# Two modulated transformer layers with mixed attention, gated mixing and feed-forward

A Trainium2 kernel in raw Bass, and a series of changes to it. Each change is traced through the code, then its result is given.

The kernel runs two layers over two 128-row inputs, and every dense weight is streamed in pieces through four-slot rings. `sp` loads a piece, `act` makes its high half in `whi`, `dve` makes the low half, and `pe` multiplies both; `lo_ready` hands a piece to `pe` and `w_used` returns its slot. Modulation vectors pass through a second ring, `mraw`: those in `MOD_PE` are multiplied on `pe` between dense pieces, and those in `MOD_DVE` are accumulated on `dve` and then reduced on `pe`. `Plan` counts in advance how often each PSUM bank is used, so that `free` and `read` can wait for the right value of `freed[b]`. Layer 0's `w_in` is handled by `start()` in four quarters of the contraction, and `read_part` adds the quarters into `z`.

## The inputs

The reference program's inputs, by name, type and shape:

~~~text
x_prompt: float32 [1, 128, 2048]
x_sample: float32 [1, 128, 2048]
cache_a_k: float32 [1, 2, 6, 128, 128]
cache_a_v: float32 [1, 2, 6, 128, 128]
cache_b_k: float32 [1, 2, 2, 128, 128]
cache_b_v: float32 [1, 2, 2, 128, 128]
c: float32 [1, 2048]
c_ctx: float32 [2048]
mod_w: float32 [2, 2048, 12288]
mod_b: float32 [2, 12288]
norm_mix_pre: float32 [2, 2048]
norm_mix_post: float32 [2, 2048]
norm_ffn_pre: float32 [2, 2048]
norm_ffn_post: float32 [2, 2048]
w_in: float32 [2, 2048, 4608]
w_out: float32 [2, 2048, 2048]
rpb_a: float32 [2, 6, 15, 31]
sink_b: float32 [2, 2, 3]
gmlp_ln_g: float32 [2, 512]
gmlp_ln_b: float32 [2, 512]
gmlp_w: float32 [2, 4, 128, 128]
gmlp_b: float32 [2, 4, 128]
w_gate: float32 [2, 2048, 5632]
w_up: float32 [2, 2048, 5632]
w_down: float32 [2, 5632, 2048]
~~~

## The kernel

This version passes the check below. Parts that the changes do not touch are left out, as marked.

~~~python
from contextlib import ExitStack
import numpy as np
import concourse.bass as bass
from concourse import mybir
F32 = mybir.dt.float32
F32R = mybir.dt.float32r
ALU = mybir.AluOpType
ACT = mybir.ActivationFunctionType
AX_X = mybir.AxisListType.X
P = 128
D = 2048
KD = D // P
DEPTH = 2
CH = 512
ND = D // CH
NH = 6
KVB = 2
GC = 4
W_IN = 4608
W_INC = W_IN // CH
Q_A, K_A, V_A, Q_B, K_B, V_B, U_C, V_C = 0, 768, 1536, 2304, 3072, 3328, 3584, 4096
FF = 5632
FFC = FF // CH
GROUPS = [(0, 4), (4, 4), (8, 3)]
NMODC = 6 * D // CH
SCALE = float(P) ** -0.5
EPS = 1e-6
NEG = -1e30
GRID = 64
KB = 2
UNIT = KD // KB
RING = 4
LEFT = 2
LEAD = 4
IN_ONE = {1: range(0, 4), 5: range(4, 8)}
IN_FIRST, IN_SECOND = {3: range(0, 4)}, {3: range(4, 8)}
LOAD_ONE = {0: [0], 1: [1], 2: [2], 3: [3], 4: [4], 5: [5], 6: [6], 7: [7]}
LOAD_FIRST, LOAD_SECOND = ({0: [j], 2: [j + 1], 4: [j + 2], 6: [j + 3]} for j in (0, 4))
MOD_INIT = 2 * ND
MOD_WIN = W_INC // 2
MOD_OUT = ND // 2
MOD_PE = [2, 3, 4, 9, 10]
MOD_DVE = [5, 6, 7, 8, 11]
MPIECES = 2 * KD
FFN_PIECE = [104, 472]
DVE_SPAN = 252
def dve_piece_at(v, i):
    if v == 11:
        return FFN_PIECE[1] + 8 + 5 * i // 2
    return FFN_PIECE[0] + 7 + DVE_SPAN * (MPIECES * MOD_DVE.index(v) + i) // (4 * MPIECES - 1)
def dve_reduce_at(v):
    return dve_piece_at(v, MPIECES - 1)
DVE_PIECES = {dve_piece_at(v, i): (v, i) for v in MOD_DVE for i in range(MPIECES)}
MOD_FETCH = {g - 3: e for g, e in DVE_PIECES.items()}
MOD_REDUCE = {dve_reduce_at(v): v for v in MOD_DVE}
MOD_TAIL = {dve_reduce_at(v) + 2: v for v in MOD_DVE}
MOD_ROW = {dve_reduce_at(v) + 3: v for v in MOD_DVE}
MOD_COLS = {dve_reduce_at(v) + 9: v for v in MOD_DVE}
def dve_op(v, i, s=0):
    return (MOD_DVE.index(v) * MPIECES + i) * 2 + s
def ring_piece(m=None, j=0, v=None, i=0):
    if v is None:
        return m * UNIT + j + MPIECES * sum(d < vector_of(m) for d in MOD_DVE)
    return MOD_INIT * UNIT + MPIECES * (v - 2) + i
def vector_of(m):
    return 0 if m < MOD_INIT else MOD_PE[(m - MOD_INIT) // ND]
GELU_BEFORE = [("turn_ck", 1), ("turn", 1, 1)]
BANKS = ["A0", "A1", "B0", "B1", "M", "X0", "X1", "T"]
def attention_steps():
    def mods(*parts):
        return [(f"mod_{p}",) for p in parts]
    s = mods("first") + [("turn", 0, b) for b in range(5)] + mods("second")
    s += [("score", 0), ("gate",), ("turn_ws",), ("turn_ck", 0), ("turn_ck", 1)] + mods("tail", "first")
    s += [("score", 1)] + [("turn", 1, b) for b in range(3)] + [("soft", 0)] + mods("second")
    s += [("norm_v", 0), ("turn", 1, 3), ("turn", 1, 4), ("value", 0), ("soft", 1)] + mods("tail", "first")
    s += [("score", 2), ("norm_v", 1)] + mods("second") + [("value", 1)] + mods("tail", "first")
    s += [("score", 3), ("soft", 2), ("gate_c", 0), ("gate_c", 1)] + mods("second")
    s += [("value", 2), ("soft", 3), ("turn_c", 0), ("turn_c", 1)] + mods("tail", "first")
    s += [("value", 3)] + mods("second", "tail")
    return s
def mod_ends(m):
    return m < MOD_INIT or m % ND == ND - 1
def mod_tail_of(m):
    return m if m < MOD_INIT else vector_tail(vector_of(m))
def vector_tail(v):
    return MOD_INIT + v - 2
QUARTER = 2 * W_INC
def start_piece(q):
    n, r = divmod(q, QUARTER)
    return n, r // 2, 2 * n + r % 2
START_MOD = {QUARTER * n + r: (2 * n + 2 + i // 2, range(4 * (i % 2), 4 * (i % 2) + 4))
             for n in range(ND - 1) for i, r in enumerate((1, 4, 7, 10))}
START_MOD.update({QUARTER * 2 + 13: (MOD_INIT, range(0, 4)), QUARTER * 2 + 16: (MOD_INIT, range(4, 8))})
START_MOD.update({QUARTER * 3 + r: (MOD_INIT + 1 + i // 2, range(4 * (i % 2), 4 * (i % 2) + 4))
                  for i, r in enumerate((1, 4, 7, 10, 13, 16))})
START_FETCH = {g + 3 + h: (m, js[2 * h:2 * h + 2]) for g, (m, js) in START_MOD.items() for h in range(2)}
def start_chunk(m):
    return (m % 2) * ND + m // 2
def score_banks(n):
    return [range(0, 4), range(4, 6)] if n < 2 else [range(0, 2), range(2, 4), range(4, 6)]
class Plan:
    def __init__(self):
        self.unit, self.mod, self.use = 0, 0, dict.fromkeys(BANKS, 0)
        self.fills, self.fill = dict.fromkeys(BANKS, 0), {}
        self.at = {}
        self.turn_bank = 0
        self.acc_bank = 0
        self.mark(("init",))
        self.take("X0")
        self.mods(MOD_INIT)
        for l in range(DEPTH):
            self.pre(l, 0)
            self.mark((l, "win"))
            self.unit += W_INC
            self.mods(0 if l else MOD_WIN)
            self.takes(["A0", "A1"], (W_INC + 1) // 2 if l else ND * W_INC // 2)
            self.takes(["B0", "B1"], W_INC // 2 if l else ND * W_INC // 2)
            self.mark((l, "att"))
            self.attention(l)
            self.mark((l, "out"))
            self.unit += ND
            self.takes(["A0", "A1", "B0", "B1"], ND // 2)
            self.mods(MOD_OUT + 1)
            self.pre(l, 1)
            for g, (_, n) in enumerate(GROUPS):
                self.mark((l, "up", g))
                self.unit += 2 * n
                self.takes(["A0", "A1", "B0", "B1", "X0", "X1"], n)
                if g == 1:
                    self.gate(l, 1)
                self.mark((l, "down", g))
                self.unit += n if n < 4 else ND
                self.takes(["A0", "A1", "B0", "B1"], ND // 2)
    def mark(self, key):
        self.at[key] = (self.unit, self.mod, dict(self.use))
    def mods(self, n):
        self.mod += n
        self.takes(["M", "T"], n)
    def takes(self, banks, n):
        for b in banks:
            self.use[b] += n
            if b in ("X0", "X1", "T"):
                self.fills[b] += n
# ... lines 144 to 148 left out
    def turn(self):
        self.turn_bank ^= 1
        return self.take(("X0", "X1")[self.turn_bank])
    def acc(self):
        self.acc_bank = (self.acc_bank + 1) % 4
        return self.take(BANKS[self.acc_bank])
    def pre(self, l, which):
        self.mark((l, "pre", which))
        self.at[(l, "pre_uses", which)] = [[self.take(f"X{s}") for s in range(2)] for _ in range(KD // 4)]
    def gate(self, l, which):
        self.at[(l, "gate_use", which)] = self.take("X1")
    def attention(self, l):
        uses = []
        for step in attention_steps():
            mine = self.mod
            banks = []
            if step[0] in ("turn", "turn_ck", "turn_ws", "turn_c"):
                banks = [self.turn()]
            elif step[0] == "score":
                banks = [self.acc() for _ in score_banks(step[1])]
            elif step[0] == "value":
                banks = [self.turn() for _ in range(2 if step[1] < 2 else 3)] + [self.acc() for _ in range(2)]
            elif step[0] == "gate_c":
                banks = [self.acc()]
            elif step[0] == "gate":
                self.gate(l, 0)
            elif step[0] == "mod_first":
                self.mods(1)
            uses.append((step, banks, mine if step[0] == "mod_first" else mine - 1))
        self.at[(l, "attention")] = uses
def build_program(nc, a):
    plan = Plan()
    TOTAL = plan.unit * UNIT
    xin = [a["x_prompt"][0], a["x_sample"][0]]
    xout = [a["out_0"][0], a["out_1"][0]]
    def four(ap):
        return ap.rearrange("p (t c) -> p t c", t=4)
    with ExitStack() as ctx:
        def sem(name):
            return ctx.enter_context(nc.semaphore(name))
        def sb(name, shape, dt=F32, at=ctx):
            return at.enter_context(nc.sbuf_tensor(name, shape, dt))
        bank = {b: ctx.enter_context(nc.psum_tensor(f"bank_{b}", [P, CH], F32)) for b in BANKS}
# ... lines 192 to 259 left out
        PADW = 2 * GRID - 1
        rpb_pad = nc.dram_tensor("rpb_pad", [DEPTH * NH * 3, PADW], F32, kind="Internal").ap()
        rpb_rows = nc.dram_tensor("rpb_rows", [GRID, DEPTH * NH * 3, PADW], F32, kind="Internal").ap()
        gate_rows = nc.dram_tensor("gate_rows", [DEPTH * 2, 2 * KD, P], F32, kind="Internal").ap()
# ... lines 264 to 321 left out
        def mraw_ready(engine, q):
            engine.wait_ge(mraw_landed[q % RING], 16 * (q // RING + 1))
        def xt_count(l, which):
            return 16 * l + 8 * (which + 1)
# ... lines 326 to 328 left out
        def vec_count(l, which):
            return 2 * l + which + ND
        N_CONST = 13
        N_ATT = 12
        block = ctx.enter_context(nc.Block())
        @block.sync
        def _(sp):
            def mod_room(q):
                q -= RING
                if q < 0:
                    return
                for v in MOD_DVE:
                    i = q - ring_piece(v=v)
                    if 0 <= i < MPIECES:
                        return sp.wait_ge(acc_step, dve_op(v, i, 1) + 1)
                sp.wait_ge(mod_used, q - MPIECES * sum(ring_piece(v=v) <= q for v in MOD_DVE) + 1)
            def mod_piece(q, lv, k, n):
                src = a["mod_w"][lv, k * P:(k + 1) * P, n:n + KB * CH].rearrange("p (t n) -> p t n", n=CH)
# ... lines 347 to 356 left out
            def chunk(u, w, row0, col, pieces=UNIT, ph=0):
                for j in range(pieces):
                    piece(u, ph + j, w[row0 + j * KB * P:row0 + (j + 1) * KB * P, bass.ds(col, CH)])
            def mod_chunk(m, l, js=range(UNIT), col=None):
                for j in js:
                    q = ring_piece(m, j)
                    if m < MOD_INIT:
                        src = a["mod_w"][l, j * KB * P:(j + 1) * KB * P, col * CH:(col + 1) * CH]
                        mod_room(q)
                        sp.dma_start(mraw[:, q % RING], src.rearrange("(t p) n -> p t n", p=P)).then_inc(
                            mraw_landed[q % RING], 16)
                    else:
                        lv, v = divmod(vector_of(m), 6)
                        mod_piece(q, lv, ND * (m % ND) + j // 2, v * D + j % 2 * KB * CH)
            def both(u, w, col, m=0, l=0, behind={}, js=range(UNIT)):
                for j in js:
                    piece(u, j, w[j * KB * P:(j + 1) * KB * P, bass.ds(col, CH)])
                    if j in behind:
                        mod_chunk(m, l, behind[j])
            def first_unit(u, w, col):
                both(u, w, col, js=range(LEAD))
            def both_rest(u, w, col, m, l):
                for j in range(LEAD):
                    mod_chunk(m, l, LOAD_FIRST.get(j, []))
                both(u, w, col, m, l, LOAD_FIRST, range(LEAD, UNIT))
            def start_load(q):
                _, c, j = start_piece(q)
                piece(0, q, a["w_in"][0, j * KB * P:(j + 1) * KB * P, c * CH:(c + 1) * CH])
            for m in range(2):
                mod_chunk(m, 0, range(0, 4), start_chunk(m))
                if m == 0:
                    for q in range(LEAD):
                        start_load(q)
                mod_chunk(m, 0, range(4, 8), start_chunk(m))
            for q in range(LEAD, ND * QUARTER):
                start_load(q)
                if q in START_FETCH:
                    m, js = START_FETCH[q]
                    mod_chunk(m, 0, js, start_chunk(m))
            for q in range(ND * QUARTER, ND * QUARTER + LEAD + 1):
                if q in START_FETCH:
                    m, js = START_FETCH[q]
                    mod_chunk(m, 0, js)
            for l in range(DEPTH):
                if l:
                    u, _, _ = plan.at[(l, "win")]
                    w = a["w_in"][l]
                    both(u, w, 0, js=range(LEAD, UNIT))
                    for i in range(1, W_INC):
                        both(i + u, w, i * CH)
                u, m, _ = plan.at[(l, "out")]
                w = a["w_out"][l]
                first_unit(u, w, 0)
                for step, _, m_att in plan.at[(l, "attention")]:
                    if step[0] == "mod_first":
                        mod_chunk(m_att, l)
                both_rest(u, w, 0, m, l)
                both(u + 1, w, CH, m, l, LOAD_SECOND)
                for i in range(1, ND // 2):
                    both(i * 2 + u, w, i * 2 * CH, i + m, l, LOAD_FIRST)
                    both(i * 2 + (u + 1), w, i * 2 * CH + CH, i + m, l, LOAD_SECOND)
                first_unit(plan.at[(l, "up", 0)][0], a["w_gate"][l], 0)
                mod_chunk(m + MOD_OUT, l)
                for g, (c0, n) in enumerate(GROUPS):
                    u, _, _ = plan.at[(l, "up", g)]
                    both(u, a["w_gate"][l], c0 * CH, js=range(0 if g else LEAD, UNIT))
                    for i in range(0, n - 1):
                        chunk(i * 2 + (u + 1), a["w_up"][l], 0, i * CH + c0 * CH)
                        chunk(i * 2 + (u + 2), a["w_gate"][l], 0, i * CH + (c0 + 1) * CH)
                    chunk(u + 2 * n - 1, a["w_up"][l], 0, (c0 + n - 1) * CH)
                    u, m, _ = plan.at[(l, "down", g)]
# ... lines 428 to 433 left out
                if l + 1 < DEPTH:
                    first_unit(plan.at[(l + 1, "win")][0], a["w_in"][l + 1], 0)
            sp.wait_ge(kv_stored, 16 * 4 * DEPTH)
            for n in range(ND):
# ... lines 438 to 443 left out
        def _(pool):
# ... lines 445 to 449 left out
            def load(dst, src, s):
                pool.dma_start(dst, src).then_inc(s, 16)
# ... lines 452 to 486 left out
            for l in range(DEPTH):
                n_rstd += 1
                power(ms[:], rstd[:], ms_ready, n_rstd, rstd_ready)
                pool.wait_ge(xt_ready, xt_count(l, 0))
                pool.wait_ge(w_used, (plan.at[(l, "win")][0] + 4) * UNIT)
                load(ck[:, 0:NH, :], a["cache_a_k"][0, l].rearrange("h k d -> k h d"), att_loaded)
                load(ck[:, NH:, :], a["cache_b_k"][0, l].rearrange("h k d -> k h d"), att_loaded)
# ... lines 494 to 542 left out
        def _(pe):
            def free(b, i):
                pe.wait_ge(freed[b], i + 1)
            def read(b, i):
                pe.wait_ge(freed[b], i + 2)
            def dense(u, pair, i, hi, lo, nk=KD, ph=0, ready=None, m=None, behind={}):
                free(pair + "0", i)
                free(pair + "1", i)
                for j in range(nk // KB):
                    pe.wait_ge(lo_ready, u * UNIT + (ph + j + 1))
                    slot = (ph + j) % RING
                    for kb in range(KB):
                        k = j * KB + kb
                        if ready:
                            ready(k)
                        mm = products(pair, k, hi, lo, slot, kb, nk)
                    mm.then_inc(w_used, 1)
                    if j in behind:
                        mod(m, behind[j])
                    dve_vector(u * UNIT + ph + j)
            def dve_vector(g):
                if g in MOD_REDUCE:
                    v = MOD_REDUCE[g]
                    pe.wait_ge(acc_step, dve_op(v, MPIECES))
                    for s in range(2):
                        for c in range(ND):
# ... lines 569 to 571 left out
                if g in MOD_TAIL:
                    vector_turn(vector_tail(MOD_TAIL[g]), rsel4)
            def products(pair, k, hi, lo, slot, kb, nk=KD, first=0, last=None):
                for s in range(2):
                    t = slice(s * P, (s + 1) * P)
# ... lines 577 to 581 left out
            def start():
                for m in range(2):
                    mod(m)
                    mod_tail(m)
                turn_x(0, 0, 0)
                use = plan.at[(0, "win")][2]
                for q in range(ND * QUARTER):
                    n, c, j = start_piece(q)
                    r = q % QUARTER
                    e = W_INC * n + c
                    pair = "AB"[e % 2]
                    if r % 2 == 0:
                        for s in range(2):
                            free(f"{pair}{s}", use[f"{pair}{s}"] + e // 2)
                    if r == 0:
                        pe.wait_ge(xt_ready, 2 * (n + 1))
                    pe.wait_ge(lo_ready, q + 1)
                    for kb in range(KB):
                        mm = products(pair, j * KB + kb, xt_hi, xt_lo, q % RING, kb, first=4 * n, last=4 * n + 3)
                    mm.then_inc(w_used, 1)
                    if q in START_MOD:
                        mod(*START_MOD[q])
                    if n + 1 < ND and r == 6:
                        mod_tail(2 * n + 2)
                    if n + 1 < ND and r == 12:
                        mod_tail(2 * n + 3)
                        turn_x(0, 0, n + 1)
                mod_tail(MOD_INIT + ND - 1)
            def mod(m, js=range(UNIT)):
                if m >= MOD_INIT:
                    return mod_quarter(m, js)
                for j in js:
# ... lines 614 to 619 left out
                    mm.then_inc(mod_used, 1)
            def mod_quarter(m, js):
                for j in js[::2]:
                    for i in (j, j + 1):
                        mraw_ready(pe, ring_piece(m, i))
                    k = ND * (m % ND) + j // 2
                    for c in range(ND):
                        mm = pe.matmul(bank["M"][32 * c:32 * c + 32, :], cond[:, 2 * k:2 * k + 32],
                                       mraw[:, ring_piece(m, j + c // 2) % RING, c % 2, :], start=(k == 0), stop=(k == KD - 1))
                        if c % 2:
                            mm.then_inc(mod_used, 1)
            def mod_tail(m):
                if not mod_ends(m):
                    return
                if m == MOD_INIT + ND - 1:
                    pe.wait_ge(rsel4_ready, 1)
                    pe.wait_ge(ones_ready, 1)
                vector_turn(mod_tail_of(m), rsel if m < MOD_INIT else rsel4)
# ... lines 638 to 654 left out
            def pre(l, which):
                def ready(k):
                    if k in (1, 3):
                        turn_x(l, which, 2 + k // 2)
                    if k % 4 == 0:
                        pe.wait_ge(xt_ready, xt_count(l, which) - 8 + 2 * (k // 4 + 1))
                turn_x(l, which, 0)
                turn_x(l, which, 1)
                return ready
# ... lines 664 to 734 left out
                        b, i = banks[0]
                        free(b, i)
                        for g in range(GC):
                            mm = pe.matmul(bank[b][:, g * P:(g + 1) * P], wst[:, g, :],
                                           z[:, s, V_C + g * P:V_C + (g + 1) * P], start=True, stop=True)
                        mm.then_inc(filled[b], 1)
                    elif kind == "turn_c":
                        s = step[1]
                        read(*got[("gate_c", s)][0])
                        turn(*banks[0], [z[:, s, U_C + g * P:U_C + (g + 1) * P] for g in range(GC)])
                    if banks:
                        got[step] = banks
                return got
            pe.wait_ge(const_loaded, 16 * N_CONST)
            pe.wait_ge(freed["X0"], 1)
            for t in range(4):
                mm = pe.transpose(bank["X0"][:, t * P:(t + 1) * P], vrows[:, t, :], ident[:])
            mm.then_inc(filled["X0"], 1)
            pe.wait_ge(cond_ready, 1)
            start()
            for l in range(DEPTH):
                u, _, use = plan.at[(l, "win")]
                def pair(i, ready=None):
                    dense(i * 2 + u, "A", i + use["A0"], xt_hi, xt_lo, ready=ready)
                    dense(i * 2 + (u + 1), "B", i + use["B0"], xt_hi, xt_lo)
                if l:
                    pair(0, pre(l, 0))
                    for i in range(1, W_INC // 2):
                        pair(i)
                    dense(u + W_INC - 1, "A", use["A0"] + W_INC // 2, xt_hi, xt_lo)
                got = attention(l)
                u, m, use = plan.at[(l, "out")]
                for step, banks in got.items():
                    if step[0] in ("value", "turn_c"):
                        for b, i in banks[-2:]:
                            read(b, i)
                for i in range(0, ND // 2):
                    dense(i * 2 + u, "A", i + use["A0"], xt_hi, xt_lo, m=i + m, behind=IN_FIRST)
                    dense(i * 2 + (u + 1), "B", i + use["B0"], xt_hi, xt_lo, m=i + m, behind=IN_SECOND)
                    mod_tail(i + m)
                mod(m + MOD_OUT)
                mod_tail(m + MOD_OUT)
                ready = pre(l, 1)
                for g, (c0, n) in enumerate(GROUPS):
                    u, _, use = plan.at[(l, "up", g)]
                    def turn_hidden(i):
                        for s in range(2):
                            read(f"B{s}", i + use[f"B{s}"])
                            turn(f"X{s}", i + use[f"X{s}"], [hid[:, s, t * P:(t + 1) * P] for t in range(4)])
                    dense(u, "A", use["A0"], xt_hi, xt_lo, ready=None if g else ready)
                    for i in range(0, n - 1):
                        dense(i * 2 + (u + 1), "B", i + use["B0"], xt_hi, xt_lo)
                        dense(i * 2 + (u + 2), "A", i + (use["A0"] + 1), xt_hi, xt_lo)
                        turn_hidden(i)
                    dense(u + 2 * n - 1, "B", use["B0"] + n - 1, xt_hi, xt_lo)
                    def hidden_first(k):
                        if k == KB:
# ... lines 792 to 800 left out
                    for i in range(ND):
                        p = "AB"[i % 2]
                        dense(u, p, use2[p + "0"] + i // 2, ht_hi, ht_lo, nk=4 * n, ph=2 * n * i,
                              ready=hidden_ready if i else hidden_first)
        def ahead(split, u, ph=0, pieces=UNIT, between=None, leave=0):
            for j in range(pieces - leave):
                split(u, ph + LEAD + j)
                if between and j == pieces - 1 - max(leave, 1):
                    between()
        def left_over(split, u, ph=0, pieces=UNIT, part=None):
            for j in range(LEFT) if part is None else [part]:
                split(u, ph + LEAD + pieces - LEFT + j)
        def past_end(u, ph):
            return isinstance(u, int) and u * UNIT + ph >= TOTAL
        @block.scalar
        def _(act):
            n_sq = [0]
            n_hi = [0]
            def split(u, ph):
# ... lines 820 to 824 left out
                act.copy(whi[:, ph % RING], raw[:, ph % RING]).then_inc(hi_ready, 1)
                if u * UNIT + ph in MOD_ROW:
                    v = MOD_ROW[u * UNIT + ph]
                    act.wait_ge(acc_read, MOD_DVE.index(v) + 1)
                    row(vector_tail(v))
            def fill_of(b, i):
                act.wait_ge(filled[b], plan.fill.get((b, i), i + 1) if isinstance(i, int) else i + 1)
# ... lines 832 to 836 left out
            def high(dst, src):
                n_hi[0] += 1
                act.copy(dst, src).then_inc(hi_x, 1)
            def mod_row(i):
                if not mod_ends(i):
                    return
                act.wait_ge(mod_used, i * UNIT + UNIT)
                row(mod_tail_of(i))
# ... lines 845 to 848 left out
            def squares(l, which, m=None):
                for n in range(ND):
                    if m and n == ND - 1:
                        mod_row(m)
                    for s in range(2):
                        if l or which:
                            act.wait_ge(x_new, 16 * l - 8 * (1 - which) + 2 * n + s + 1)
                        square(x[:, s, n * CH:(n + 1) * CH], ssx[:, s, n:n + 1])
# ... lines 857 to 870 left out
            def pre(l, which, m=None):
                squares(l, which, m)
                act.wait_ge(vec_ready, vec_count(l, which))
                for b in range(ND):
                    pre_part(l, which, b)
            def start():
                for m in range(2):
                    mod_row(m)
                act.wait_ge(vec_ready, 1)
                pre_part(0, 0, 0)
                for q in range(ND * QUARTER):
                    n, r = divmod(q, QUARTER)
                    split(0, q + LEAD)
                    if n + 1 < ND and r in (5, 11):
                        mod_row(2 * n + 2 + (r == 11))
                    if n + 1 < ND and r == 13:
                        act.wait_ge(vec_ready, n + 2)
                        pre_part(0, 0, n + 1)
                mod_row(MOD_INIT + ND - 1)
            def attention(l):
                z_complete(act, l)
                for step, banks, m in plan.at[(l, "attention")]:
                    kind = step[0]
                    if step in GELU_BEFORE:
                        s = GELU_BEFORE.index(step)
                        act.activation(z[:, s, U_C:W_IN], z[:, s, U_C:W_IN], ACT.Gelu_apprx_tanh).then_inc(gelu_ready, 1)
                    if kind == "mod_second":
                        mod_row(m)
                    elif kind in ("turn", "turn_ck", "turn_ws"):
                        b, i = banks[0]
                        dst = {"turn": qkt, "turn_ck": ckt, "turn_ws": wst}[kind]
                        j = step[-1] if kind != "turn_ws" else 0
                        if b == "X0":
                            fill_of(b, i)
                            act.copy(dst[:, 4 * j:4 * j + 4, :], four(bank[b][:])).then_inc(freed[b], 1)
                    elif kind == "score":
                        n = step[1]
                        s, ty = divmod(n, 2)
                        w = P * (1 + s)
                        act.wait_ge(nm_ready, 4 * l + n + 1)
                        for (b, i), heads in zip(banks, score_banks(n)):
                            for j, h in enumerate(heads):
                                dst = prob[:, n % 2, h, 0:w]
                                src = dst if n == 2 else bank[b][:, j * w:(j + 1) * w]
                                ins = act.activation(dst, src, ACT.Exp, bias=nmax[:, n, h:h + 1],
                                                     scale=1.0 if n == 2 else SCALE, accum_out=den[:, n, h:h + 1])
                            if n != 2:
                                ins.then_inc(freed[b], 1)
                        if ty:
                            ins = act.activation(esink[:, n, :], esink[:, n, :], ACT.Exp)
                        ins.then_inc(exp_ready, 1) if ty or n == 2 else exp_last(n)
                    elif kind == "value":
                        n = step[1]
                        s, ty = divmod(n, 2)
                        for j, (b, i) in enumerate(banks[:-2]):
                            if b == "X0":
                                fill_of(b, i)
                                k = min(4, NH * (1 + s) - 4 * j)
                                act.copy(pt[:, 4 * j:4 * j + k, :], four(bank[b][:])[:, 0:k, :]).then_inc(freed[b], 1)
                        for (b, i), heads in zip(banks[-2:], (range(0, 4), range(4, 6))):
                            fill_of(b, i)
                            k = len(heads)
                            k0 = ty * NH + heads[0]
                            high(xt_hi[:, k0:k0 + k, s * P:(s + 1) * P], four(bank[b][:])[:, 0:k, :])
                    elif kind == "turn_c":
                        s = step[1]
                        b, i = banks[0]
                        fill_of(b, i)
                        high(xt_hi[:, 12:16, s * P:(s + 1) * P], four(bank[b][:]))
            def exp_last(n):
                act.activation(esink[:, n, 0:1], nmax[:, n, 0:1], ACT.Copy).then_inc(exp_ready, 1)
            act.wait_ge(freed["X0"], 2)
            act.activation(silu_c[:].rearrange("p c t -> p (c t)"), vcols[:, 3 * P:3 * P + 2 * KD],
                           ACT.Silu).then_inc(silu_ready, 1)
            for j in range(LEAD):
                split(0, j)
            act.wait_ge(x_loaded, 32)
            squares(0, 0)
            start()
            for l in range(DEPTH):
                u, _, _ = plan.at[(l, "win")]
                if l:
                    pre(l, 0)
                    for i in range(W_INC):
                        ahead(split, i + u)
                attention(l)
                u, m, use = plan.at[(l, "out")]
                for i in range(ND):
                    ahead(split, u + i, between=(lambda: mod_row(m + i // 2)) if i % 2 else None,
                          leave=LEFT if i == ND - 1 else 0)
                    act.wait_ge(w_used, (u + i + 1) * UNIT)
                    b = f"{'AB'[i % 2]}0"
                    act.copy(f[:, 0, i * CH:(i + 1) * CH], bank[b][:]).then_inc(freed[b], 1)
                    for s in range(2):
                        b = f"{'AB'[i % 2]}{s}"
                        act.wait_ge(freed[b], use[b] + i // 2 + 2)
                        square(f[:, s, i * CH:(i + 1) * CH], ssq[:, s, i:i + 1])
                left_over(split, u + ND - 1)
                pre(l, 1, m + MOD_OUT)
                for g, (c0, n) in enumerate(GROUPS):
                    u, _, use = plan.at[(l, "up", g)]
                    def silu(u, i, first=False):
                        act.wait_ge(w_used, u * UNIT + UNIT)
                        if not (first and g == 0 and l == 0):
                            act.wait_ge(freed["B1"], i + (use["B1"] + 1))
                        for s in range(2):
                            act.activation(sil[:, s, :], bank[f"A{s}"][:], ACT.Silu).then_inc(freed[f"A{s}"], 1)
                    def hidden_high(i):
                        for s in range(2):
                            act.wait_ge(filled[f"X{s}"], i + (use[f"X{s}"] + 1))
                            act.wait_ge(x_loaded, 32)
                            act.copy(ht_hi[:, bass.ds(i * 4, 4), s * P:(s + 1) * P],
                                     four(bank[f"X{s}"][:])).then_inc(ht_hi_ready, 1)
                    ahead(split, u)
                    silu(u, 0, True)
                    for i in range(0, n - 1):
                        ahead(split, i * 2 + (u + 1))
                        ahead(split, i * 2 + (u + 2))
                        silu(i * 2 + (u + 2), i + 1)
                        hidden_high(i)
                    ahead(split, u + 2 * n - 1)
                    hidden_high(n - 1)
                    u, _, use2 = plan.at[(l, "down", g)]
                    for i in range(ND):
                        if n == 4:
                            ahead(split, u + i)
                            act.wait_ge(w_used, (u + i + 1) * UNIT)
                        else:
                            ahead(split, u, 2 * n * i, 2 * n, leave=LEFT if i == ND - 1 else 0)
                            act.wait_ge(w_used, u * UNIT + 2 * n * (i + 1))
                        for s in range(2):
# ... lines 1002 to 1010 left out
        def _(dve):
# ... lines 1012 to 1030 left out
            def accumulate(v, i):
# ... lines 1032 to 1035 left out
                if i == 0 and MOD_DVE.index(v):
                    dve.wait_ge(acc_read, MOD_DVE.index(v))
                for s in range(2):
                    c = cond[:, 2 * k + s:2 * k + s + 1]
# ... lines 1040 to 1046 left out
            def fill_of(b, i):
                dve.wait_ge(filled[b], plan.fill.get((b, i), i + 1) if isinstance(i, int) else i + 1)
            def mod_cols(i, col=None):
                if not mod_ends(i):
                    return
                if i >= MOD_INIT:
                    return vector_cols(vector_of(i))
                dve.wait_ge(filled["T"], mod_tail_of(i) + 1)
                dve.tensor_copy(modt[:, col * 8:col * 8 + 8], bank["T"][:, 0:8]).then_inc(freed["T"], 1)
# ... lines 1056 to 1101 left out
            def pre(l, which, after_first=None):
                dve.wait_ge(vec_ready, vec_count(l, which))
                for b in range(ND):
                    pre_part(l, which, b)
                    if after_first and b == 0:
                        after_first()
            def start():
                def part(n):
                    norm_vectors(0, 0, slice(4 * n, 4 * n + 4), 2 * (n + 1))
                    dve.wait_ge(vec_ready, n + 1)
                    pre_part(0, 0, n)
                for m in range(2):
                    mod_cols(m, start_chunk(m))
                part(0)
                for q in range(ND * QUARTER):
                    n, c, _ = start_piece(q)
                    r = q % QUARTER
                    split(0, q + LEAD)
                    if r % 2:
                        read_part(n, c, q)
                    if n + 1 < ND and r == 7:
                        mod_cols(2 * n + 2, start_chunk(2 * n + 2))
                    if n + 1 < ND and r == 13:
                        mod_cols(2 * n + 3, start_chunk(2 * n + 3))
                        part(n + 1)
                mod_cols(MOD_INIT + ND - 1)
            def read_part(n, c, q):
                dve.wait_ge(w_used, q + 1)
                for s in range(2):
# ... lines 1131 to 1134 left out
                    else:
                        dve.tensor_scalar(t, bank[b][:], 1.0, None, ALU.mult).then_inc(freed[b], 1)
            def read_out(u, col, pair, used=None):
                dve.wait_ge(w_used, used or u * UNIT + UNIT)
                for s in range(2):
                    dve.tensor_scalar(z[:, s, bass.ds(col, CH)], bank[f"{pair}{s}"][:], 1.0, None,
                                      ALU.mult).then_inc(freed[f"{pair}{s}"], 1)
            def gate_vector(l, which):
                v = 3 * which + 2
# ... lines 1144 to 1168 left out
            def attention(l):
# ... lines 1170 to 1172 left out
                for step, banks, m in plan.at[(l, "attention")]:
# ... lines 1174 to 1223 left out
                    elif kind == "value":
# ... lines 1225 to 1231 left out
                        for (b, i), heads in zip(banks[-2:], (range(0, 4), range(4, 6))):
                            k = len(heads)
                            k0 = ty * NH + heads[0]
                            t = (slice(None), slice(k0, k0 + k), slice(s * P, (s + 1) * P))
                            low(xt_lo[t], four(bank[b][:])[:, 0:k, :], xt_hi[t], freed[b])
                    elif kind == "norm_v":
                        s = step[1]
# ... lines 1239 to 1257 left out
                    elif kind == "turn_c":
                        s = step[1]
                        b, i = banks[0]
                        t = (slice(None), slice(12, 16), slice(s * P, (s + 1) * P))
                        low(xt_lo[t], four(bank[b][:]), xt_hi[t], freed[b])
            dve.memset(vrows, 0.0).then_inc(vrows_clear, 1)
            dve.memset(minus_half[:], -0.5)
# ... lines 1265 to 1268 left out
            ins.then_inc(ones_ready, 1)
            for b in BANKS:
                dve.memset(clear[:, BANKS.index(b):BANKS.index(b) + 1], 0.0).then_inc(freed[b], 1)
            fill_of("X0", 0)
            dve.tensor_copy(vcols[:], bank["X0"][:]).then_inc(freed["X0"], 1)
            link(dve.memset(rsel4[:], 0.0))
            dve.wait_ge(const_loaded, 16 * N_CONST)
            for c in range(ND):
                q = slice(32 * c, 32 * c + 32)
                ins = dve.tensor_copy(rsel4[q, 2 * c:2 * c + 2], rsel[q, :])
            ins.then_inc(rsel4_ready, 1)
            dve.wait_ge(silu_ready, 1)
            dve.tensor_copy(cond[:, 0:2 * KD].rearrange("p (t c) -> p t c", c=2),
                            silu_c[:].rearrange("p c t -> p t c")).then_inc(cond_ready, 1)
            for j in range(LEAD):
                split(0, j)
            normalise(0, 0)
            start()
            for l in range(DEPTH):
                if l:
                    pre(l, 0, lambda: left_over(split, u, 2 * n * (ND - 1), 2 * n, 1))
                u, _, use = plan.at[(l, "win")]
                def pair(i):
                    ahead(split, i * 2 + u)
                    read_out(i * 2 + u, i * 2 * CH, "A")
                    ahead(split, i * 2 + (u + 1))
                    read_out(i * 2 + (u + 1), i * 2 * CH + CH, "B")
                if l:
                    for i in range(W_INC // 2):
                        pair(i)
                    ahead(split, u + W_INC - 1)
                    read_out(u + W_INC - 1, (W_INC - 1) * CH, "A")
                gate_vector(l, 0)
                attention(l)
                u, m, use = plan.at[(l, "out")]
                for i in range(ND):
                    ahead(split, u + i, leave=LEFT if i == ND - 1 else 0)
                    dve.wait_ge(w_used, (u + i + 1) * UNIT)
                    b = f"{'AB'[i % 2]}1"
                    dve.tensor_copy(f[:, 1, i * CH:(i + 1) * CH], bank[b][:]).then_inc(freed[b], 1)
                    if i % 2:
                        mod_cols(m + i // 2)
                    gated(l, 0, i)
                post(l, 0, lambda: left_over(split, u + ND - 1, part=0))
                def last_mod():
                    mod_cols(m + MOD_OUT)
                    norm_vectors(l, 1)
                normalise(l, 1, last_mod)
                pre(l, 1, lambda: left_over(split, u + ND - 1, part=1))
                for g, (c0, n) in enumerate(GROUPS):
                    u, _, use = plan.at[(l, "up", g)]
# ... lines 1320 to 1332 left out
                    first = 2 * (FFC * l + c0)
                    ahead(split, u)
                    for i in range(0, n - 1):
                        ahead(split, i * 2 + (u + 1))
                        multiply(i * 2 + (u + 1), i)
                        ahead(split, i * 2 + (u + 2))
                        hidden_low(i, first)
                    ahead(split, u + 2 * n - 1)
                    multiply(u + 2 * n - 1, n - 1)
                    if g == 1:
# ... lines 1343 to 1347 left out
                    for i in range(ND):
                        if n == 4:
                            ahead(split, u + i)
                            dve.wait_ge(w_used, (u + i + 1) * UNIT)
                        else:
                            ahead(split, u, 2 * n * i, 2 * n, leave=LEFT if i == ND - 1 else 0)
                            if i:
                                gated(l, 1, i - 1)
# ... lines 1356 to 1365 left out
_INS = ['x_prompt', 'x_sample', 'cache_a_k', 'cache_a_v', 'cache_b_k', 'cache_b_v', 'c', 'c_ctx', 'mod_w', 'mod_b',
        'norm_mix_pre', 'norm_mix_post', 'norm_ffn_pre', 'norm_ffn_post', 'w_in', 'w_out', 'rpb_a', 'sink_b',
        'gmlp_ln_g', 'gmlp_ln_b', 'gmlp_w', 'gmlp_b', 'w_gate', 'w_up', 'w_down']
_OUTS = [(1, 128, 2048), (1, 128, 2048), (1, 2, 6, 128, 128), (1, 2, 6, 128, 128), (1, 2, 2, 128, 128), (1, 2, 2, 128, 128)]
# ... lines 1370 to 1389 left out
def kernel(**inputs):
# ... lines 1391 to 1394 left out
    for name, v in [(n, inputs[n]) for n in _INS] + list(constants().items()):
        v = np.ascontiguousarray(v)
        arrays[f"in_{name}"] = v
        args[name] = nc.dram_tensor(f"in_{name}", v.shape, F32, kind="ExternalInput").ap()
    for i, shape in enumerate(_OUTS):
        args[f"out_{i}"] = nc.dram_tensor(f"out_{i}", shape, F32, kind="ExternalOutput").ap()
# ... lines 1401 to 1404 left out
~~~

## The check

Each version is built for the chip and then run in the instruction-level simulator with its race detector on. The run must end, and the outputs must be finite and agree with the reference within bounds. A version can fail by a data race (a PSUM bank conflict among them), a semaphore race, a deadlock, NaN or inf, wrong values, a read of memory that it has not written, or a refusal by the build. The simulator fills memory that was never written with NaN and refuses most reads of bytes that still belong to an earlier tile.

## Change 1, to the kernel above

~~~diff
--- before.py
+++ after.py
@@ -39,23 +39,21 @@
 MOD_INIT = 2 * ND
 MOD_WIN = W_INC // 2
 MOD_OUT = ND // 2
-MOD_PE = [2, 3, 4, 9, 10]
-MOD_DVE = [5, 6, 7, 8, 11]
+MOD_PE = [2, 3, 4, 8, 9, 10]
+MOD_DVE = [5, 6, 7, 11]
 MPIECES = 2 * KD
 FFN_PIECE = [104, 472]
-DVE_SPAN = 252
+DVE_FIRST = {5: FFN_PIECE[0] + 8, 6: FFN_PIECE[0] + 92, 7: FFN_PIECE[0] + 176, 11: FFN_PIECE[1] + 8}
 def dve_piece_at(v, i):
-    if v == 11:
-        return FFN_PIECE[1] + 8 + 5 * i // 2
-    return FFN_PIECE[0] + 7 + DVE_SPAN * (MPIECES * MOD_DVE.index(v) + i) // (4 * MPIECES - 1)
+    return DVE_FIRST[v] + 5 * i // 2
 def dve_reduce_at(v):
     return dve_piece_at(v, MPIECES - 1)
 DVE_PIECES = {dve_piece_at(v, i): (v, i) for v in MOD_DVE for i in range(MPIECES)}
 MOD_FETCH = {g - 3: e for g, e in DVE_PIECES.items()}
 MOD_REDUCE = {dve_reduce_at(v): v for v in MOD_DVE}
 MOD_TAIL = {dve_reduce_at(v) + 2: v for v in MOD_DVE}
-MOD_ROW = {dve_reduce_at(v) + 3: v for v in MOD_DVE}
-MOD_COLS = {dve_reduce_at(v) + 9: v for v in MOD_DVE}
+MOD_ROW = {dve_reduce_at(v) + 5: v for v in MOD_DVE}
+MOD_COLS = {dve_reduce_at(v) + 8: v for v in MOD_DVE}
 def dve_op(v, i, s=0):
     return (MOD_DVE.index(v) * MPIECES + i) * 2 + s
 def ring_piece(m=None, j=0, v=None, i=0):
@@ -112,9 +110,9 @@
             self.pre(l, 0)
             self.mark((l, "win"))
             self.unit += W_INC
-            self.mods(0 if l else MOD_WIN)
-            self.takes(["A0", "A1"], (W_INC + 1) // 2 if l else ND * W_INC // 2)
-            self.takes(["B0", "B1"], W_INC // 2 if l else ND * W_INC // 2)
+            self.mods(MOD_WIN)
+            self.takes(["A0", "A1"], (W_INC + 1) // 2)
+            self.takes(["B0", "B1"], W_INC // 2)
             self.mark((l, "att"))
             self.attention(l)
             self.mark((l, "out"))
@@ -399,11 +397,14 @@
                     mod_chunk(m, 0, js)
             for l in range(DEPTH):
                 if l:
-                    u, _, _ = plan.at[(l, "win")]
+                    u, m, _ = plan.at[(l, "win")]
                     w = a["w_in"][l]
-                    both(u, w, 0, js=range(LEAD, UNIT))
-                    for i in range(1, W_INC):
-                        both(i + u, w, i * CH)
+                    both_rest(u, w, 0, m, l)
+                    both(u + 1, w, CH, m, l, LOAD_SECOND)
+                    for i in range(1, W_INC // 2):
+                        both(i * 2 + u, w, i * 2 * CH, i + m, l, LOAD_FIRST)
+                        both(i * 2 + (u + 1), w, i * 2 * CH + CH, i + m, l, LOAD_SECOND)
+                    both(u + W_INC - 1, w, (W_INC - 1) * CH)
                 u, m, _ = plan.at[(l, "out")]
                 w = a["w_out"][l]
                 first_unit(u, w, 0)
@@ -753,10 +754,11 @@
             pe.wait_ge(cond_ready, 1)
             start()
             for l in range(DEPTH):
-                u, _, use = plan.at[(l, "win")]
+                u, m, use = plan.at[(l, "win")]
                 def pair(i, ready=None):
-                    dense(i * 2 + u, "A", i + use["A0"], xt_hi, xt_lo, ready=ready)
-                    dense(i * 2 + (u + 1), "B", i + use["B0"], xt_hi, xt_lo)
+                    dense(i * 2 + u, "A", i + use["A0"], xt_hi, xt_lo, ready=ready, m=i + m, behind=IN_FIRST)
+                    dense(i * 2 + (u + 1), "B", i + use["B0"], xt_hi, xt_lo, m=i + m, behind=IN_SECOND)
+                    mod_tail(i + m)
                 if l:
                     pair(0, pre(l, 0))
                     for i in range(1, W_INC // 2):
@@ -948,11 +950,15 @@
             squares(0, 0)
             start()
             for l in range(DEPTH):
-                u, _, _ = plan.at[(l, "win")]
+                u, m, _ = plan.at[(l, "win")]
                 if l:
                     pre(l, 0)
-                    for i in range(W_INC):
-                        ahead(split, i + u)
+                    ahead(split, u)
+                    ahead(split, u + 1, between=lambda: mod_row(m))
+                    for i in range(1, W_INC // 2):
+                        ahead(split, i * 2 + u)
+                        ahead(split, i * 2 + (u + 1), between=lambda: mod_row(i + m))
+                    ahead(split, u + W_INC - 1)
                 attention(l)
                 u, m, use = plan.at[(l, "out")]
                 for i in range(ND):
@@ -1287,12 +1293,13 @@
             for l in range(DEPTH):
                 if l:
                     pre(l, 0, lambda: left_over(split, u, 2 * n * (ND - 1), 2 * n, 1))
-                u, _, use = plan.at[(l, "win")]
+                u, m, use = plan.at[(l, "win")]
                 def pair(i):
                     ahead(split, i * 2 + u)
                     read_out(i * 2 + u, i * 2 * CH, "A")
                     ahead(split, i * 2 + (u + 1))
                     read_out(i * 2 + (u + 1), i * 2 * CH + CH, "B")
+                    mod_cols(i + m)
                 if l:
                     for i in range(W_INC // 2):
                         pair(i)
~~~

The change moves modulation vector 8 to `MOD_PE` behind layer 1's `w_in`, respaces the `MOD_DVE` vectors, and makes `Plan` count `w_in` uses of the A and B banks alike in both layers. Two things are to be checked: whether layer 1's `mod_row`, `mod_tail` and `mod_cols` follow one chunk order, and whether `use` after layer 0's `w_in` equals the bank fills `start()` makes.

Layer 1's `w_in` takes chunks 20 to 23, after 8 + 4 + 5 + 3 earlier ones. `pe` calls `mod_tail(i + m)`, `act` calls `mod_row(m)` and then `mod_row(i + m)`, and `dve` calls `mod_cols(i + m)`, all with rising i. `mod_ends` holds only for 23, where `mod_row` waits for `mod_used` 23 * 8 + 8 = 192, the total of 24 chunks. That order agrees.

`start()` walks `e = W_INC * n + c` from 0 to 35, so A and B are filled 18 times each, and `read_part` signals `freed[b]` once per read. The new `takes` records 5 for A and 4 for B, so the snapshot at `self.mark((l, "att"))` is 13 and 14 short.

An addition into `z` announces its end by `freed[b]`, so a threshold for finished `z` built on that snapshot is met after the first quarter. `pool` also waits for `xt_ready` 8, which comes before the last quarter's products. Its stores of `z`, counted by `kv_stored`, stand in lines left out; one that starts at `K_A` = 768 can then read while `read_part(3, 1, 57)` still adds into columns 512 to 1023. `free(b, i)` in attention is short too, but follows `start()`.

Verdict: it fails with a data race.

Result: the version failed with a data race.

~~~text
RaceCondition: Single-core race (core 0)
WRITE(z) without proper synchronization with prior op READ(z) that updates kv_stored to 16, but this WRITE only waited on kv_stored >= 0. The prior op is SDMA packets on SWDGE queue 0 (qPoolDynamic) engines 0,1,2,3,4,5,6,7,8,9,10,11,12,13,14,15 (#30 on engine 0).
Prior Instruction I-2354 :  PL DMACopy out=[dt.float32@out_2_set:[[128, 128], [16384, 6], [1, 128]]] in=[dt.float32@z_set+768:[[9216, 128], [128, 6], [1, 128]]] queue=qPoolDynamic mode=Copy oob_is_err=True cce_op=AluOpType.bypass single_packet=False ant_dge_precooked=False  update:S[kv_stored]+=16
[cut]
~~~

## Change 2, to the kernel above

~~~diff
--- before.py
+++ after.py
@@ -54,8 +54,8 @@
 MOD_FETCH = {g - 3: e for g, e in DVE_PIECES.items()}
 MOD_REDUCE = {dve_reduce_at(v): v for v in MOD_DVE}
 MOD_TAIL = {dve_reduce_at(v) + 2: v for v in MOD_DVE}
-MOD_ROW = {dve_reduce_at(v) + 3: v for v in MOD_DVE}
-MOD_COLS = {dve_reduce_at(v) + 9: v for v in MOD_DVE}
+MOD_ROW = {dve_reduce_at(v) + 5: v for v in MOD_DVE}
+MOD_COLS = {dve_reduce_at(v) + 8: v for v in MOD_DVE}
 def dve_op(v, i, s=0):
     return (MOD_DVE.index(v) * MPIECES + i) * 2 + s
 def ring_piece(m=None, j=0, v=None, i=0):
~~~

The change makes `act` write each `MOD_DVE` vector's row two split pieces later and makes `dve` take its columns one split piece earlier. Two things are to be checked: whether `act` can reach `row` at its new `MOD_ROW` piece while `pe` is at `vector_turn`, and whether `dve` can wait for `filled["T"]` at each new `MOD_COLS` piece, including one in `left_over`, without a cycle.

`dve_reduce_at` gives R = 172, 236, 299, 363 and 557. In `dense`, `mm.then_inc(w_used, 1)` precedes `dve_vector`, so when `pe` stands at `vector_turn` at piece R + 2, R + 3 pieces have been released and the reduction at R has been issued. `act` writes the row at R + 5, whose `whi` slot belonged to piece R + 1. The rows at 177, 241, 304, 368 and 562 lie inside the `ahead` blocks 172 to 179, 236 to 243, 300 to 307, 366 to 369 and 556 to 563, before the `w_used` waits that follow those blocks. `act` reaches every row.

The columns are taken at R + 8, which is 180, 244, 307, 371 and 565. `dve` has by then split everything through R + 7, while `pe` needs only pieces through R + 2 to reach its turn. Piece R + 8 also reuses the slot of R + 4, which `pe` multiplies after that turn. Piece 371 is part 1 of `left_over` (344 + 18 + 4 + 6 - 2 + 1); its slot was piece 367's, and `pe` turned at 365. No circle closes.

Verdict: it passes the check.

Result: the version passed the check.

## Change 3, on top of change 2

~~~diff
--- before.py
+++ after.py
@@ -39,15 +39,13 @@
 MOD_INIT = 2 * ND
 MOD_WIN = W_INC // 2
 MOD_OUT = ND // 2
-MOD_PE = [2, 3, 4, 9, 10]
-MOD_DVE = [5, 6, 7, 8, 11]
+MOD_PE = [2, 3, 4, 8, 9, 10]
+MOD_DVE = [5, 6, 7, 11]
 MPIECES = 2 * KD
 FFN_PIECE = [104, 472]
-DVE_SPAN = 252
+DVE_FIRST = {5: FFN_PIECE[0] + 8, 6: FFN_PIECE[0] + 92, 7: FFN_PIECE[0] + 176, 11: FFN_PIECE[1] + 8}
 def dve_piece_at(v, i):
-    if v == 11:
-        return FFN_PIECE[1] + 8 + 5 * i // 2
-    return FFN_PIECE[0] + 7 + DVE_SPAN * (MPIECES * MOD_DVE.index(v) + i) // (4 * MPIECES - 1)
+    return DVE_FIRST[v] + 5 * i // 2
 def dve_reduce_at(v):
     return dve_piece_at(v, MPIECES - 1)
 DVE_PIECES = {dve_piece_at(v, i): (v, i) for v in MOD_DVE for i in range(MPIECES)}
@@ -112,7 +110,7 @@
             self.pre(l, 0)
             self.mark((l, "win"))
             self.unit += W_INC
-            self.mods(0 if l else MOD_WIN)
+            self.mods(MOD_WIN)
             self.takes(["A0", "A1"], (W_INC + 1) // 2 if l else ND * W_INC // 2)
             self.takes(["B0", "B1"], W_INC // 2 if l else ND * W_INC // 2)
             self.mark((l, "att"))
@@ -399,11 +397,14 @@
                     mod_chunk(m, 0, js)
             for l in range(DEPTH):
                 if l:
-                    u, _, _ = plan.at[(l, "win")]
+                    u, m, _ = plan.at[(l, "win")]
                     w = a["w_in"][l]
-                    both(u, w, 0, js=range(LEAD, UNIT))
-                    for i in range(1, W_INC):
-                        both(i + u, w, i * CH)
+                    both_rest(u, w, 0, m, l)
+                    both(u + 1, w, CH, m, l, LOAD_SECOND)
+                    for i in range(1, W_INC // 2):
+                        both(i * 2 + u, w, i * 2 * CH, i + m, l, LOAD_FIRST)
+                        both(i * 2 + (u + 1), w, i * 2 * CH + CH, i + m, l, LOAD_SECOND)
+                    both(u + W_INC - 1, w, (W_INC - 1) * CH)
                 u, m, _ = plan.at[(l, "out")]
                 w = a["w_out"][l]
                 first_unit(u, w, 0)
@@ -753,15 +754,21 @@
             pe.wait_ge(cond_ready, 1)
             start()
             for l in range(DEPTH):
-                u, _, use = plan.at[(l, "win")]
+                u, m, use = plan.at[(l, "win")]
+                if l == 0:
+                    m -= 1
                 def pair(i, ready=None):
-                    dense(i * 2 + u, "A", i + use["A0"], xt_hi, xt_lo, ready=ready)
-                    dense(i * 2 + (u + 1), "B", i + use["B0"], xt_hi, xt_lo)
+                    dense(i * 2 + u, "A", i + use["A0"], xt_hi, xt_lo, ready=ready, m=i + m, behind=IN_FIRST)
+                    dense(i * 2 + (u + 1), "B", i + use["B0"], xt_hi, xt_lo, m=i + m, behind=IN_SECOND)
+                    mod_tail(i + m)
                 if l:
                     pair(0, pre(l, 0))
-                    for i in range(1, W_INC // 2):
-                        pair(i)
-                    dense(u + W_INC - 1, "A", use["A0"] + W_INC // 2, xt_hi, xt_lo)
+                for i in range(1, W_INC // 2):
+                    pair(i)
+                dense(u + W_INC - 1, "A", use["A0"] + W_INC // 2, xt_hi, xt_lo, m=m + W_INC // 2,
+                      behind={} if l else IN_ONE)
+                if l == 0:
+                    mod_tail(m + W_INC // 2)
                 got = attention(l)
                 u, m, use = plan.at[(l, "out")]
                 for step, banks in got.items():
@@ -948,11 +955,15 @@
             squares(0, 0)
             start()
             for l in range(DEPTH):
-                u, _, _ = plan.at[(l, "win")]
+                u, m, _ = plan.at[(l, "win")]
                 if l:
                     pre(l, 0)
-                    for i in range(W_INC):
-                        ahead(split, i + u)
+                    ahead(split, u)
+                    ahead(split, u + 1, between=lambda: mod_row(m))
+                    for i in range(1, W_INC // 2):
+                        ahead(split, i * 2 + u)
+                        ahead(split, i * 2 + (u + 1), between=lambda: mod_row(i + m))
+                    ahead(split, u + W_INC - 1)
                 attention(l)
                 u, m, use = plan.at[(l, "out")]
                 for i in range(ND):
@@ -1287,12 +1298,13 @@
             for l in range(DEPTH):
                 if l:
                     pre(l, 0, lambda: left_over(split, u, 2 * n * (ND - 1), 2 * n, 1))
-                u, _, use = plan.at[(l, "win")]
+                u, m, use = plan.at[(l, "win")]
                 def pair(i):
                     ahead(split, i * 2 + u)
                     read_out(i * 2 + u, i * 2 * CH, "A")
                     ahead(split, i * 2 + (u + 1))
                     read_out(i * 2 + (u + 1), i * 2 * CH + CH, "B")
+                    mod_cols(i + m)
                 if l:
                     for i in range(W_INC // 2):
                         pair(i)
~~~

The change moves modulation vector 8 to `MOD_PE` behind layer 1's `w_in`, respaces the `MOD_DVE` vectors, and has `pe` run the later `pair(i)` calls and the last `w_in` `dense` in both layers. Two things are to be checked: whether every layer-0 `dense` and `mod` on `pe` has matching loads, splits and bank releases beside `start()`, and whether vector 7's columns precede layer 1's `norm_vectors`.

`start()` on `pe` consumes layer 0's 72 `w_in` pieces and fills A0 for the last time at e = 34, which `dve` reads in `read_part(3, 7, 69)`. The later `pair(i)` calls now stand outside `if l`. With u = 0, `pair(1)` runs `dense(2, "A", 1, ...)`: `free("A0", 1)` asks for `freed["A0"]` at 2, and `lo_ready` is asked for 17. Both were passed long before.

The last A0 wait in `start()` asked for 18: one from the memset and 17 reads through e = 32. The new first matmul into `bank_A0` therefore has no order after the read of e = 34. The Trainium skill's PSUM page states that two engines on one bank and quadrant at once collide. `sp`, `act` and `dve` keep their `w_in` loops under `if l`, so nothing matches these calls. The repeated `mod` of chunks 8 to 11 is a second fault, met only behind a later piece.

Vector 7 ends at 280 + 77 = 357 and its columns come at 365. `dve` splits 360 to 365 at i = 2 of the last down group, before the final output chunk that layer 1's normalisation needs. That place holds.

Verdict: it fails with a data race.

Result: the version failed with a data race.

~~~text
PsumBankConflict: PSUM bank conflict (core 0): PE WRITE(bank_A0) and the earlier DVE READ(bank_A0) both use PSUM bank 0, partitions 0-31, and nothing orders them: the earlier instruction is DVE instruction #218 and engine PE is only synchronized with DVE instructions through #215. Two engines may not access one 2048-byte PSUM bank within the same 32-partition quadrant at the same time, reads included and whether or not their bytes overlap (here partitions 0-127 on DVE and 0-127 on PE): the bank is one single-ported RAM per partition and the hardware does not arbitrate. On trn2 the NEFF runs to completion and NRT reports TRAINIUM_NC_ERROR_TYPE_PSUM_COLLISION (NRT_EXEC_COMPLETED_WITH_ERR, code 1004), a colliding read can return corrupted data and a colliding Activation or DVE write is mostly dropped; measured for every pairing of a PE write, an Activation read or write and a DVE read or write in one block, clean across quadrants and across banks. Order the two with a semaphore wait, or put them on different banks. (neuron-cc's scheduler fences such pairs, in a pass concourse does not run; Tile serializes the accesses to each PSUM bank.)
[cut]
~~~

## Change 4, on top of change 2

~~~diff
--- before.py
+++ after.py
@@ -39,15 +39,13 @@
 MOD_INIT = 2 * ND
 MOD_WIN = W_INC // 2
 MOD_OUT = ND // 2
-MOD_PE = [2, 3, 4, 9, 10]
-MOD_DVE = [5, 6, 7, 8, 11]
+MOD_PE = [2, 3, 4, 8, 9, 10]
+MOD_DVE = [5, 6, 7, 11]
 MPIECES = 2 * KD
 FFN_PIECE = [104, 472]
-DVE_SPAN = 252
+DVE_FIRST = {5: FFN_PIECE[0] + 8, 6: FFN_PIECE[0] + 92, 7: FFN_PIECE[0] + 176, 11: FFN_PIECE[1] + 8}
 def dve_piece_at(v, i):
-    if v == 11:
-        return FFN_PIECE[1] + 8 + 5 * i // 2
-    return FFN_PIECE[0] + 7 + DVE_SPAN * (MPIECES * MOD_DVE.index(v) + i) // (4 * MPIECES - 1)
+    return DVE_FIRST[v] + 5 * i // 2
 def dve_reduce_at(v):
     return dve_piece_at(v, MPIECES - 1)
 DVE_PIECES = {dve_piece_at(v, i): (v, i) for v in MOD_DVE for i in range(MPIECES)}
@@ -112,7 +110,7 @@
             self.pre(l, 0)
             self.mark((l, "win"))
             self.unit += W_INC
-            self.mods(0 if l else MOD_WIN)
+            self.mods(MOD_WIN)
             self.takes(["A0", "A1"], (W_INC + 1) // 2 if l else ND * W_INC // 2)
             self.takes(["B0", "B1"], W_INC // 2 if l else ND * W_INC // 2)
             self.mark((l, "att"))
@@ -399,11 +397,14 @@
                     mod_chunk(m, 0, js)
             for l in range(DEPTH):
                 if l:
-                    u, _, _ = plan.at[(l, "win")]
+                    u, m, _ = plan.at[(l, "win")]
                     w = a["w_in"][l]
-                    both(u, w, 0, js=range(LEAD, UNIT))
-                    for i in range(1, W_INC):
-                        both(i + u, w, i * CH)
+                    both_rest(u, w, 0, m, l)
+                    both(u + 1, w, CH, m, l, LOAD_SECOND)
+                    for i in range(1, W_INC // 2):
+                        both(i * 2 + u, w, i * 2 * CH, i + m, l, LOAD_FIRST)
+                        both(i * 2 + (u + 1), w, i * 2 * CH + CH, i + m, l, LOAD_SECOND)
+                    both(u + W_INC - 1, w, (W_INC - 1) * CH)
                 u, m, _ = plan.at[(l, "out")]
                 w = a["w_out"][l]
                 first_unit(u, w, 0)
@@ -753,10 +754,11 @@
             pe.wait_ge(cond_ready, 1)
             start()
             for l in range(DEPTH):
-                u, _, use = plan.at[(l, "win")]
+                u, m, use = plan.at[(l, "win")]
                 def pair(i, ready=None):
-                    dense(i * 2 + u, "A", i + use["A0"], xt_hi, xt_lo, ready=ready)
-                    dense(i * 2 + (u + 1), "B", i + use["B0"], xt_hi, xt_lo)
+                    dense(i * 2 + u, "A", i + use["A0"], xt_hi, xt_lo, ready=ready, m=i + m, behind=IN_FIRST)
+                    dense(i * 2 + (u + 1), "B", i + use["B0"], xt_hi, xt_lo, m=i + m, behind=IN_SECOND)
+                    mod_tail(i + m)
                 if l:
                     pair(0, pre(l, 0))
                     for i in range(1, W_INC // 2):
@@ -948,11 +950,15 @@
             squares(0, 0)
             start()
             for l in range(DEPTH):
-                u, _, _ = plan.at[(l, "win")]
+                u, m, _ = plan.at[(l, "win")]
                 if l:
                     pre(l, 0)
-                    for i in range(W_INC):
-                        ahead(split, i + u)
+                    ahead(split, u)
+                    ahead(split, u + 1, between=lambda: mod_row(m))
+                    for i in range(1, W_INC // 2):
+                        ahead(split, i * 2 + u)
+                        ahead(split, i * 2 + (u + 1), between=lambda: mod_row(i + m))
+                    ahead(split, u + W_INC - 1)
                 attention(l)
                 u, m, use = plan.at[(l, "out")]
                 for i in range(ND):
@@ -1287,12 +1293,13 @@
             for l in range(DEPTH):
                 if l:
                     pre(l, 0, lambda: left_over(split, u, 2 * n * (ND - 1), 2 * n, 1))
-                u, _, use = plan.at[(l, "win")]
+                u, m, use = plan.at[(l, "win")]
                 def pair(i):
                     ahead(split, i * 2 + u)
                     read_out(i * 2 + u, i * 2 * CH, "A")
                     ahead(split, i * 2 + (u + 1))
                     read_out(i * 2 + (u + 1), i * 2 * CH + CH, "B")
+                    mod_cols(i + m)
                 if l:
                     for i in range(W_INC // 2):
                         pair(i)
~~~

The change moves modulation vector 8 from `MOD_DVE` to `MOD_PE`, computes its four chunks behind layer 1's `w_in` units on all engines, and respaces vectors 5, 6 and 7 over the layer-0 feed-forward pieces. Two things are to be checked: whether `ring_piece` and `mod_room` give `mraw` slots in one order for all engines, and whether vector 7's columns are written before layer 1's normalisation reads them.

Chunk 19 ends at `mraw` position 159. Vectors 5, 6 and 7 take 160 to 255, chunks 20 to 23 take 8 * 20 + 96 = 256 to 287, vectors 9 and 10 reach 351, and vector 11 starts at 352. `sp` issues in that order: chunk 19 follows piece 107, the fetches of vectors 5 to 7 run from piece 109 to 354, and `both_rest` of layer 1 follows piece 371. `mod_room` makes position 256 wait for `acc_step` 186, the end of vector 7's piece 28 at 252. Position 260 waits for `mod_used` 256 - 96 + 1 = 161, chunk 20's first piece. Every slot has one order and its own release.

Vector 7 runs from piece 280 to 357, and `pe` turns it at 359 with 360 pieces released. `act` writes the row at 362, reusing piece 358's slot, inside its block 360 to 365 and before its wait for `w_used` 362. `dve` takes the columns at 365, the end of its block for i = 2. The final output chunk, i = 3, and layer 1's normalisation follow. The rows of vectors 5 and 6, at 194 and 278, likewise lie inside the blocks 188 to 195 and 276 to 283, before the waits for `w_used` 192 and 280. `act` calls `mod_row(23)` after piece 434, whose slot was piece 430's, and `pe` multiplies chunk 23's last piece behind piece 427. Vector 8's `mod_cols(23)` precedes `gate_vector(l, 0)`.

Verdict: it passes the check.

Result: the version passed the check.

## Change 5, to the kernel above

~~~diff
--- before.py
+++ after.py
@@ -54,7 +54,7 @@
 MOD_FETCH = {g - 3: e for g, e in DVE_PIECES.items()}
 MOD_REDUCE = {dve_reduce_at(v): v for v in MOD_DVE}
 MOD_TAIL = {dve_reduce_at(v) + 2: v for v in MOD_DVE}
-MOD_ROW = {dve_reduce_at(v) + 3: v for v in MOD_DVE}
+MOD_ROW = {dve_reduce_at(v) + 4: v for v in MOD_DVE}
 MOD_COLS = {dve_reduce_at(v) + 9: v for v in MOD_DVE}
 def dve_op(v, i, s=0):
     return (MOD_DVE.index(v) * MPIECES + i) * 2 + s
~~~

The change makes `act` write each `MOD_DVE` vector's row after the split of the piece four past its reduction, instead of three. Two things are to be checked: whether `act` can reach that split and its `acc_read` wait while `pe` is held at `vector_turn` two pieces past the reduction, and whether `dve` at `MOD_COLS` still gets its `filled["T"]` count without holding back a piece `act` needs.

The reductions stand at R = 172, 236, 299, 363 and 557, and `MOD_TAIL` puts `vector_turn` at R + 2. `dense` raises `w_used` before `dve_vector`, so a held `pe` has released R + 3 pieces. The new row piece R + 4 reuses the `whi` slot of piece R, which is among them. `act.wait_ge(acc_read, MOD_DVE.index(v) + 1)` concerns the reduction, which `pe` issued at R, ahead of the turn. The rows at 176, 240, 303, 367 and 561 fall in the `ahead` blocks 172 to 179, 236 to 243, 300 to 307, 366 to 369 and 556 to 563, before `act` waits for those units' products. The row is always reached.

`MOD_COLS` stays at R + 9, which is 181, 245, 308, 372 and 566. Before it `dve` has split pieces through R + 8. `pe` needs low halves only through R + 2, and the load of R + 4 needs the `raw` slot of piece R, which `dve` left long before. Piece 372 is 46 * 8 + 4, the first of layer 1's `pair(0)`, seven pieces beyond the turn at 365. `filled["T"]` therefore arrives without `dve` withholding anything `act` awaits.

Verdict: it passes the check.

Result: the version passed the check.
